# A change to a kernel

A Trainium2 kernel in raw Bass. Each change is traced through the code before it is run; then its result is given, and at the end why.

## The inputs

From the reference program:

~~~python
D_MODEL = 1024
BATCH = 1
SEQ = 256
DEPTH = 2
CHUNK = 64
N_A_LAYERS = max(1, DEPTH // 2)
N_B_LAYERS = DEPTH - N_A_LAYERS
N_HEADS = 16
HEAD_DIM = D_MODEL // N_HEADS
Q_BLOCK = 128
CONV_K = 31
N_EXPERTS = 16
N_GROUPS = 4
EXPERTS_PER_GROUP = N_EXPERTS // N_GROUPS
TOP_K = 2
D_EXPERT = D_MODEL
MOE_BLOCK = 256
ALPHA = (2.0 * DEPTH) ** 0.25
BETA = (8.0 * DEPTH) ** -0.25
LN_EPS = 1e-5
kernel_name = "yoco_conformer_fox_grouped_moe_deepnorm"
_drawn_inputs = setup_inputs
def setup_inputs(seed: int = 0) -> dict:
    key = jax.random.key(seed)
    ks = jax.random.split(key, 32)
    D, H, F, E = D_MODEL, N_HEADS, D_EXPERT, N_EXPERTS
    f32 = jnp.float32
    def nrm(i, shape, scale):
        return jax.random.normal(ks[i], shape, f32) * scale
    w_kvf = jnp.concatenate([
        nrm(20, (D, D), D ** -0.5),
        nrm(21, (D, D), BETA * D ** -0.5),
        nrm(22, (D, H), 0.1 * D ** -0.5)], axis=1)
    return {
        "x": nrm(0, (BATCH, SEQ, D), 1.0),
        "c": nrm(1, (BATCH, D), 1.0),
        "w_ada": nrm(2, (DEPTH, D, 6 * D), 0.1 * D ** -0.5),
        "b_ada": nrm(3, (DEPTH, 6 * D), 0.01),
        "ln_mix_g": 1.0 + nrm(4, (DEPTH, D), 0.02),
        "ln_mix_b": nrm(5, (DEPTH, D), 0.02),
        "ln_ffn_g": 1.0 + nrm(6, (DEPTH, D), 0.02),
        "ln_ffn_b": nrm(7, (DEPTH, D), 0.02),
        "w_pw1": nrm(8, (N_A_LAYERS, D, 2 * D), D ** -0.5),
        "b_pw1": nrm(9, (N_A_LAYERS, 2 * D), 0.01),
        "w_dw": nrm(10, (N_A_LAYERS, CONV_K, 1, D), CONV_K ** -0.5),
        "b_dw": nrm(11, (N_A_LAYERS, D), 0.01),
        "conv_ln_g": 1.0 + nrm(12, (N_A_LAYERS, D), 0.02),
        "conv_ln_b": nrm(13, (N_A_LAYERS, D), 0.02),
        "w_pw2": nrm(14, (N_A_LAYERS, D, D), BETA * D ** -0.5),
        "b_pw2": nrm(15, (N_A_LAYERS, D), 0.01),
        "w_ada_kv": nrm(16, (D, 2 * D), 0.1 * D ** -0.5),
        "b_ada_kv": nrm(17, (2 * D,), 0.01),
        "w_kvf": w_kvf,
        "b_f": 1.0 + 4.0 * jax.random.uniform(ks[23], (H,), f32),
        "w_q": nrm(24, (N_B_LAYERS, D, D), D ** -0.5),
        "w_o": nrm(25, (N_B_LAYERS, D, D), BETA * D ** -0.5),
        "router_w": nrm(26, (D, E), D ** -0.5),
        "router_b": nrm(27, (E,), 0.01),
        "w_gate": nrm(28, (DEPTH, E, D, F), D ** -0.5),
        "w_up": nrm(29, (DEPTH, E, D, F), D ** -0.5),
        "w_down": nrm(30, (DEPTH, E, F, D), BETA * F ** -0.5),
    }
def setup_inputs(seed=0):
    import zlib
    import numpy as np
    out = dict(_drawn_inputs(seed))
    spreads = {}
    factors = {'b_pw1': 3.617, 'conv_ln_g': 3.615, 'b_ada_kv': 4.046}
    for name, (base, spread) in spreads.items():
        noise = np.random.default_rng([zlib.crc32(name.encode()), seed]).standard_normal(out[name].shape)
        drawn = base * np.exp(spread * noise) if base else spread * noise
        out[name] = __import__('jax').numpy.asarray(drawn.astype(out[name].dtype))
    for name, factor in factors.items():
        out[name] = (out[name] * factor).astype(out[name].dtype)
    return out
~~~

## The kernel

This version passes the check below. Parts that the changes do not touch are left out, as marked.

~~~python
import collections
import math
from contextlib import ExitStack
import concourse.bass as bass
from concourse import mybir
F32 = mybir.dt.float32
I32 = mybir.dt.int32
ALU = mybir.AluOpType
ACT = mybir.ActivationFunctionType
AX = mybir.AxisListType
P = 128
BANK = 512
SMALL = 32
LARGE = 64
# ... lines 15 to 17 left out
def trunk_kernel(nc, x, c, w_ada, b_ada, ln_mix_g, ln_mix_b, ln_ffn_g, ln_ffn_b,
# ... lines 19 to 21 left out
    DEPTH, E, D, F = w_gate.shape
    SEQ = x.shape[1]
    TAPS = w_dw.shape[1]
    HEADS = b_f.shape[0]
    HD = D // HEADS
    GROUPS, PER = 4, 4
    TT = SEQ // P
    KD = D // P
    KH = KD // 2
    HALF = D // 2
    PAD = TAPS - 1
    ALPHA = (2.0 * DEPTH) ** 0.25
    assert (D, F, TT, HD, E, DEPTH) == (1024, 1024, 2, 64, GROUPS * PER, 2)
    assert HALF == BANK and LARGE == 2 * SMALL and 2 * LARGE == P
# ... lines 36 to 39 left out
    ADA_G = 4
    L_ADA0_G0 = 0
    L_PW1 = L_ADA0_G0 + ADA_G
    L_ADA0_G1 = L_PW1 + 4
    L_ADA0_G2 = L_ADA0_G1 + ADA_G
    L_ADAKV = L_ADA0_G2 + ADA_G
    L_PW2 = L_ADAKV + ADA_G
    L_MOE0 = L_PW2 + 2
# ... lines 48 to 56 stand in the diff
    EXTRA = 2
    PARTED = RING + 1
    def layer_of(i):
        return next((l for l, first in enumerate((L_MOE0, L_MOE1)) if first <= i < first + 6 * E), None)
# ... lines 61 to 68 stand in the diff
        l = layer_of(i)
        if i in (L_ADA0_G2, L_ADA0_G2 + ADA_G):
            waiting.rotate(ADA_G)
        if i == L_MOE0:
            waiting = collections.deque(sorted(waiting, key=lambda s: passed_on.index(last_in[s])))
        if l is not None and i == (L_MOE0, L_MOE1)[l] + RING:
# ... lines 75 to 77 left out
        if l is None:
# ... lines 79 to 81 left out
        home.append(s)
        earlier.append(None if i in opens else last_in.get(s))
        last_in[s] = i
        visits[s] += 1
        visit.append(visits[s])
# ... lines 87 to 90 left out
    wide_ada = [[w_ada[l, :, g * 2048:(g + 1) * 2048].rearrange("(p j k) f -> j p k f", j=ADA_G, k=2)
                 for g in range(3)] for l in range(DEPTH)]
    wide_kv = w_ada_kv.rearrange("(p j k) f -> j p k f", j=ADA_G, k=2)
# ... lines 94 to 104 left out
    with ctx:
        def sb(name, shape, dt=F32):
            return ctx.enter_context(nc.sbuf_tensor(name, shape, dt))
        def sem(name):
            return ctx.enter_context(nc.semaphore(name))
        def slot(index):
            return ring[:, home[index], :] if home[index] < RING else spare
        ring = sb("ring", [P, RING, KH * D])
        xs = sb("xs", [P, TT, D])
# ... lines 114 to 121 stand in the diff
        crep = sb("crep", [P, KD, 32])
        rw = sb("rw", [P, KD + 1, E])
        rbias = sb("rbias", [P, E])
        wf = sb("wf", [P, KD, HEADS])
        bf = sb("bf", [HEADS, 1])
        ident = sb("ident", [P, P])
        before = sb("before", [P, P])
        upto = sb("upto", [P, P])
        ones = sb("ones", [P, P])
# ... lines 131 to 141 left out
        ln_cols = [sb(f"ln_cols{l}", [P, 4, KD]) for l in range(DEPTH)]
        kv_cols = colv[:, 0, 0:16]
        cols = sb("cols", [P, 6, KD])
        TURNED_MODS = 0
# ... lines 146 to 161 left out
        gate_rows = modv[0][:, 0, :]
# ... lines 163 to 170 left out
        Xg = part(BANK)
        XT = part(KH * P, to="p (k c) -> p k c", k=KH)
        hh = part(BANK)
        hhT = part(KH * P)
        yb = part(BANK)
# ... lines 176 to 190 left out
        KT = part(KD * SEQ, to="p (k t) -> p k t", k=KD)
# ... lines 192 to 202 left out
        PAIRS = HEADS // 2
# ... lines 204 to 206 left out
        ltok, fq, rmax, nmax, rsum, rinv = (part(TT * HEADS, to="p (t h) -> p t h", t=TT) for _ in range(6))
        PS = ctx.enter_context(nc.psum_tensor("PS", [P, 8, BANK], F32))
        B_GATE, B_UP, B_Y, B_M = 4, 5, 6, 7
        GATE_BANK, UP_BANK, X_BANK, HT_BANK = 4, 5, 6, 7
        GWT_BANK, DOWN_BANK = GATE_BANK, UP_BANK
# ... lines 212 to 217 stand in the diff
        mods_zeroed = sem("mods_zeroed")
        mod0_in = sem("mod0_in")
        later_in = sem("later_in")
        router_in = sem("router_in")
        x_in = sem("x_in")
# ... lines 223 to 236 left out
        ada_done = sem("ada_done")
# ... lines 238 to 252 left out
        q_cols_turned = sem("q_cols_turned")
        q_cols_ready = sem("q_cols_ready")
# ... lines 255 to 310 left out
        k_done = sem("k_done")
        k_copied = sem("k_copied")
        v_done = sem("v_done")
# ... lines 314 to 335 left out
        DVE_STEPS = (("u", 0), ("conv", (0,), (1,), 2), ("u", 1), ("conv", (0,), (3,), 1), ("conv", (0, 1), (4, 1), 2),
                     ("u", 2), ("taps", None), ("conv", (0, 1), (6, 3), 11), ("u", 3), ("conv", (0, 1), (17, 14), 12), ("u", 4),
                     ("conv", (0, 1), (29, 26), 2), ("conv", (1, 2), (28, 1), 3), ("conv", (2, 3), (4, 1), 8), ("u", 5),
                     ("ada", 1, 0), ("conv", (2, 3), (12, 9), 12), ("u", 6), ("conv", (2, 3), (24, 21), 7),
                     ("conv", (3, 4), (28, 1), 3), ("ada", 2, 1), ("u", 7), ("conv", (4,), (4,), 27))
        SHIFTS = 7
        def shifted(n):
            tile = hT[:, :, :].rearrange("p k t -> p (k t)")
# ... lines 344 to 353 left out
        def _(sp):
            def load(index, source):
                if index in opens and home[index] == PARTED:
                    sp.wait_ge(residual_added, opens[index] + 1)
                    sp.wait_ge(routed, opens[index] + 1)
# ... lines 359 to 365 stand in the diff
                if home[index] == PARTED:
                    for half in range(2):
                        sp.dma_start(parted[half].rearrange("p (k f) -> p k f", k=2),
                                     source[:, 2 * half:2 * half + 2, :]).then_inc(landed[PARTED], 16)
                    return
                sp.dma_start(slot(index).rearrange("p (k f) -> p k f", k=source.shape[1]),
                             source).then_inc(landed[home[index]], 16)
            def load_wide(index, w):
                for j in range(ADA_G):
                    load(index + j, w[j])
# ... lines 376 to 383 left out
            sp.dma_start(cact[:, :], c.rearrange("o (p k) -> (o p) k", p=P)).then_inc(c_in, 16)
            load_wide(L_ADA0_G0, wide_ada[0][0])
            load_wide(L_PW1, wide_pw1)
            load_wide(L_ADA0_G1, wide_ada[0][1])
            load_wide(L_ADA0_G2, wide_ada[0][2])
            load_wide(L_ADAKV, wide_kv)
            load_pair(L_PW2, pw2_h)
            load_experts(L_MOE0, 0)
# ... lines 392 to 399 stand in the diff
        @block.gpsimd
        def _(pool):
            pool.memset(modv[0][:, :, :], 0.0).then_inc(mods_zeroed, 1)
            pool.memset(modv[1][:, :, :], 0.0).then_inc(mods_zeroed, 1)
            pool.memset(modkv[:, :, :], 0.0).then_inc(mods_zeroed, 1)
# ... lines 405 to 408 left out
            pool.memset(ones[:, :], 1.0).then_inc(consts, 1)
# ... lines 410 to 467 left out
            def free_tiles(l):
                pool.wait_ge(routed, l + 1)
                with pool.Fori(0, E) as e:
                    blocks = pool.value_load(blocks_i[0:1, bass.ds(e, 1)], min_val=1, max_val=SEQ // SMALL)
                    pool.reg_add(passes, passes, (blocks + 1) // 2)
                    for signal, tiles in ((half_done, 2), (gate_up_done, 2), (half_down, 1), (down_done, 1)):
                        pool.wait_ge(signal, passes)
                        pool.sem_inc(tile_free, tiles)
# ... lines 476 to 481 left out
        def _(act):
# ... lines 483 to 494 left out
            act.activation(cact[:, :], cact[:, :], ACT.Silu).then_inc(c_acted, 1)
            turned = [0]
            norms = [0]
            def take_hT(dst, scale, shift, base, done, banks=(0, 2)):
                for b in banks:
# ... lines 500 to 504 left out
                    last.then_inc(done, 1)
            def take_row(l):
                act.wait_ge(row_spread, l + 1)
                act.activation(gate_row.rearrange("s (h k p) -> s h k p", h=2, k=KH),
                               PS[:, 4:6, :].rearrange("s h (p k) -> s h k p", k=KH), ACT.Copy).then_inc(row_copied, 1)
# ... lines 510 to 516 left out
            def moe(l):
# ... lines 518 to 529 left out
                def take_x(n):
                    act.wait_ge(X_summed, n + l)
                    act.activation(Xg, PS[:, X_BANK, :], ACT.Copy).then_inc(X_copied, 1)
                def large():
# ... lines 534 to 538 left out
                    act.activation(hhT, PS[:, HT_BANK, :], ACT.Copy).then_inc(hhT_copied, 1)
                    act.reg_add(n_act, n_act, 1)
                def small():
# ... lines 542 to 546 left out
                    act.activation(hhT[:, 0:KH * LARGE], PS[:, HT_BANK, 0:KH * LARGE], ACT.Copy).then_inc(hhT_copied, 1)
# ... lines 548 to 584 left out
            def take_shifted(n):
# ... lines 586 to 588 left out
                act.activation(shifted(n), PS[:, 1 + n % 3, 0:SHIFTED], ACT.Copy).then_inc(shift_copied, 1)
# ... lines 590 to 605 left out
            for k in range(KD):
                act.wait_ge(cnorm_ready, k + 1)
                act.activation(hT[:, k, :], CV[:, k, :], ACT.Silu, bias=colv[:, k, ROW_LNB:ROW_LNB + 1],
# ... lines 609 to 612 left out
            moe(0)
            layer_norm_root()
            act.wait_ge(cols_ready, 2)
            take_hT(hT, RES_SCALE, RES_SHIFT, 4, hT_copied)
            for b in (0, 2):
                act.activation(hTq[:, 2 * b:2 * b + 2, :], PS[:, 4 + b, :].rearrange("p (k t) -> p k t", k=2),
                               ACT.Copy).then_inc(hTq_copied, 1)
            turned[0] += 1
            act.wait_ge(q_cols_ready, 1)
            for b in (0, 2):
                for k in (2 * b, 2 * b + 1):
                    last = act.activation(hTq[:, k, :], hTq[:, k, :], ACT.Identity, scale=cols[:, Q_SCALE, k:k + 1],
                                          bias=cols[:, Q_SHIFT, k:k + 1])
                last.then_inc(hTq_ready, 1)
            for b in range(4):
                act.wait_ge(k_done, 1)
                act.activation(KT[:, 2 * b:2 * b + 2, :], PS[:, b, :].rearrange("p (k t) -> p k t", k=2),
                               ACT.Copy).then_inc(k_copied, 1)
            act.wait_ge(fz_ready, 1)
            act.activation(fe[0:HEADS, :], fe[0:HEADS, :], ACT.Exp, scale=-1.0).then_inc(fe_ready, 1)
            act.wait_ge(fe_ready, 1)
            act.activation(fe[0:HEADS, :], fe[0:HEADS, :], ACT.Ln, bias=ones[0:HEADS, 0:1]).then_inc(fln_ready, 1)
            for b in range(2):
                act.wait_ge(q_done, 1)
                act.activation(QT[:, 2 * b:2 * b + 2, :], PS[:, 4 + b, :].rearrange("p (k t) -> p k t", k=2),
                               ACT.Copy, scale=float(HD) ** -0.5).then_inc(q_copied, 1)
# ... lines 639 to 650 left out
            def take_o(i):
                act.wait_ge(o_done, i + 1)
                act.activation(hT[:, i, :], PS[:, 0, 0:SEQ], ACT.Copy).then_inc(o_copied, 1)
            for i in range(PAIRS + 2):
                if i >= 2:
                    take_o(i - 2)
                if i < PAIRS:
                    probs(i)
            act.wait_ge(o_copied, PAIRS)
# ... lines 660 to 662 left out
            for i, rows in enumerate((g_out, b_out)):
                one_root(i)
                act.wait_ge(spread, 1 + i)
                act.activation(rows, PS[:, 4 + 2 * i:6 + 2 * i, :].rearrange("p b n -> p (b n)"),
                               ACT.Copy).then_inc(out_rows, 1)
# ... lines 668 to 672 left out
        def _(pe):
            def quarter(index, k, n):
                if home[index] == PARTED:
                    return parted[k // 2][:, (k % 2) * D:(k % 2 + 1) * D]
                return slot(index).rearrange("p (k f) -> p k f", k=n)[:, k, :]
            def arrived(index):
                pe.wait_ge(landed[home[index]], (32 if home[index] == PARTED else 16) * visit[index])
            owed = [0]
            def behind(ins):
                if owed[0]:
                    ins.then_inc(half_free, owed[0])
                    owed[0] = 0
            def ada_load(index, j, bank):
                arrived(index + j)
                for kk in range(2):
                    k = 2 * j + kk
                    for q in range(4):
                        last = pe.matmul(PS[32 * q:32 * q + 32, bank, :], crep[:, k, :],
                                         quarter(index + j, kk, 2)[:, q * BANK:(q + 1) * BANK],
                                         start=(k == 0), stop=(k == KD - 1), tile_position=(0, 32 * q))
                        if kk == q == 0:
                            behind(last)
                if j < ADA_G - 1:
                    last.then_inc(half_free, 1)
                else:
                    last.then_inc(ada_done, 1)
                    owed[0] = 1
            def ada(index, bank):
                for j in range(ADA_G):
                    ada_load(index, j, bank)
            def spread_ln(r, bank):
                pe.wait_ge(rows_in, 32)
                for i in range(2):
                    last = pe.matmul(PS[:, bank + i, :], ones[32 * r:32 * r + 1, :],
                                     lnrows[32 * r:32 * r + 1, i * BANK:(i + 1) * BANK], start=True, stop=True)
# ... lines 708 to 713 left out
            def spread_gate(l):
                for i in range(2):
                    r, v = mod_row(modv[l], 2)(i)
                    last = pe.matmul(PS[:, 4 + i, :], ones[r:r + 1, :], v, start=True, stop=True)
                    if i == 0:
                        behind(last)
                last.then_inc(row_spread, 1)
            def turn_mod(tile, groups, at, bank=7):
                for i, g in enumerate(groups):
                    for kk in range(KH):
                        o = at + 16 * i + 4 * kk
                        last = pe.matmul(PS[:, bank, o:o + 4], tile[:, g, kk:BANK:KH], ident[:, 0:P:32],
                                         start=True, stop=True, skip_group_check=True)
                        if i == kk == 0:
                            behind(last)
                return last
            hs_turned = [0]
            def turn_h(base=0):
                n = hs_turned[0]
                for t in range(TT):
                    pe.wait_ge(h_ready, 2 * n + t + 1)
                    for b in range(4):
                        for k in (2 * b, 2 * b + 1):
                            last = pe.transpose(PS[:, base + b, (k % 2) * SEQ + t * P:(k % 2) * SEQ + (t + 1) * P],
                                                hs[:, t, k * P:(k + 1) * P], ident[:, :])
                            if t == k == 0:
                                behind(last)
                        if t == TT - 1:
# ... lines 742 to 765 stand in the diff
                    if kk == 0:
                        arrived(index + h)
                    for f in range(KD):
                        last = pe.matmul(PS[:, banks + f // 2, (f % 2) * SEQ:(f % 2 + 1) * SEQ],
                                         quarter(index + h, kk, KH)[:, f * P:(f + 1) * P], hT[:, k, :],
                                         start=(k == 0 and f % 2 == 0), stop=(k == KD - 1),
                                         skip_group_check=True)
                        if f == 0:
                            behind(last)
                    if k == KH - 1:
                        last.then_inc(half_free, 1)
                if k == KD - 1:
                    last.then_inc(done, 1)
                    owed[0] = 1
            def columns_and_turn(l):
                if l == 0:
                    ada_load(L_ADAKV, 1, 6)
                    ada_load(L_ADAKV, 2, 6)
                    turn_mod(modv[l], (1,), TURNED_MODS)
                else:
                    ada(L_ADA1_G2, 6)
                    turn_mod(modv[l], (1,), TURNED_MODS)
                    pe.wait_ge(ada_added, 7)
                turn_mod(modv[l], (2,), TURNED_MODS + 16).then_inc(cols_done, 1)
                turn_h()
            def moe(index, l):
                weights = rw[:, :, :].rearrange("p k e -> p (k e)")
                for r in range(2):
                    for strip in range(4):
                        k = 2 * strip + r
                        last = pe.matmul(PS[32 * strip:32 * strip + 32, B_UP, 0:SEQ], weights[:, k * E:k * E + 32],
                                         hT[:, k, :], start=(r == 0), stop=(r == 1),
                                         tile_position=(0, 32 * strip), skip_group_check=True)
# ... lines 799 to 804 left out
                def residual(b):
                    t, h = divmod(b, 2)
# ... lines 807 to 832 left out
                def sum_x(n):
                    pe.wait_ge(G_built, n + l)
                    for t in range(TT):
                        for h in range(2):
                            last = pe.matmul(PS[LARGE * h:LARGE * (h + 1), X_BANK, :], G[:, t, :],
                                             hs[:, t, h * HALF:(h + 1) * HALF], start=(t == 0), stop=(t == TT - 1),
                                             tile_position=(0, LARGE * h), skip_group_check=True)
# ... lines 840 to 862 left out
                def large(load):
                    n = pe.snap(n_pe) + 1
                    def product(tile, h, bank, signal):
                        arrived(tile)
                        for kk in range(KH):
                            for half in range(2):
                                last = pe.matmul(PS[LARGE * half:LARGE * (half + 1), bank, :],
                                                 XT[:, kk, LARGE * h:LARGE * (h + 1)], columns(tile, kk, half),
                                                 start=(h == 0 and kk == 0), stop=(h == 1 and kk == KH - 1),
                                                 tile_position=(0, LARGE * half), skip_group_check=True)
# ... lines 873 to 889 left out
                    for h in range(2):
                        arrived(load + 4 + h)
                        for kk in range(KH):
                            for half in range(2):
                                last = pe.matmul(PS[LARGE * half:LARGE * (half + 1), DOWN_BANK, :],
# ... lines 895 to 897 left out
                                                 tile_position=(0, LARGE * half), skip_group_check=True)
# ... lines 899 to 901 left out
                def small(load):
                    n = pe.snap(n_pe) + 1
                    pe.wait_ge(XT_copied, n + l)
                    for h in range(2):
                        arrived(load + 2 * h)
                        arrived(load + 2 * h + 1)
                        for kk in range(KH):
                            for strip in range(4):
                                last = pe.matmul(PS[SMALL * strip:SMALL * (strip + 1), GATE_BANK, :],
# ... lines 911 to 913 left out
                                                 tile_position=(0, SMALL * strip), skip_group_check=True)
# ... lines 915 to 928 left out
                    for h in range(2):
                        arrived(load + 4 + h)
                        for kk in range(KH):
                            for half in range(2):
                                strip = 2 * half + kk % 2
                                last = pe.matmul(PS[SMALL * strip:SMALL * (strip + 1), DOWN_BANK, :],
# ... lines 935 to 937 left out
                                                 tile_position=(0, SMALL * strip), skip_group_check=True)
# ... lines 939 to 941 left out
                first = pe.snap(n_pe) + 1
# ... lines 943 to 951 left out
                for e in range(E):
# ... lines 953 to 958 left out
                    if l == 0 and e == E // 2 - 1:
                        turn_mod(modkv, (0,), TURNED_MODS, HT_BANK).then_inc(kv_cols_done, 1)
# ... lines 961 to 988 left out
            def spread_taps():
                pe.wait_ge(cols_copied, 1)
                for q in range(4):
                    for s in range(4):
                        of_shift = colv[:, :, s:TAPS:4]
                        last = pe.matmul(PS[32 * s:32 * s + 32, 3, 64 * q:64 * (q + 1)].rearrange("p (k m) -> p k m", k=KD)[:, :, 0:of_shift.shape[2]],
                                         ident[:, 32 * q:32 * q + 32], of_shift, start=True, stop=True,
                                         tile_position=(0, 32 * s), skip_group_check=True)
# ... lines 997 to 1001 left out
            turn_mod(modv[0], (0,), TURNED_MODS, 1).then_inc(in_cols_turned, 1)
# ... lines 1003 to 1059 left out
            def conv_fours(i):
# ... lines 1061 to 1063 left out
                for m in range(FOURS):
                    for q in range(4):
                        last = pe.matmul(PS[32 * q:32 * q + 32, f, 0:SEQ], stacks(i)[:, q, m, :],
                                         shifted(4 * i + q)[:, 4 * m:4 * m + SEQ], start=(m == 0), stop=(m == FOURS - 1),
                                         tile_position=(0, 32 * q), skip_group_check=True)
# ... lines 1069 to 1087 left out
            for t in range(TT):
                for q in range(2):
                    r = 32 * (2 * t + q)
                    last = pe.matmul(PS[:, 2 * t + q, :], ones[r:r + 1, :], brow[r:r + 1, q * BANK:(q + 1) * BANK],
# ... lines 1092 to 1097 left out
            ada_load(L_ADAKV, 0, 6)
            pe.wait_ge(router_in, ROUTER)
            pe.wait_ge(cen_ready, KD)
            pe.wait_ge(csd_ready, 1)
            spread_gate(0)
            project(L_PW2, 0, y_ready, z_ready, begun=True)
# ... lines 1104 to 1119 stand in the diff
                    behind(last)
            last.then_inc(f_done, 1)
            pe.wait_ge(v_copied, 4)
            pe.wait_ge(hTq_ready, 4)
            project_T(L_WQ, 4, q_done, hTq, range(KH))
# ... lines 1125 to 1129 left out
            project_T(L_WQ, 4, q_done, hTq, range(KH, KH + 1))
            pe.wait_ge(ltok_copied, 1)
            pe.matmul(PS[:, 1, 0:HEADS], upto[:, :], ltok[:, 0, :], start=True, stop=True)
            pe.matmul(PS[:, 1, HEADS:2 * HEADS], ones[:, :], ltok[:, 0, :], start=True, stop=False)
            pe.matmul(PS[:, 1, HEADS:2 * HEADS], upto[:, :], ltok[:, 1, :], start=False, stop=True)
            for r in (0, HD):
                fc = PS[r:r + HEADS, 2, :]
                for n in range(2):
                    pe.matmul(fc[:, n * P:(n + 1) * P], ltok[:, 0, :], upto[:, :], start=True, stop=True,
                              tile_position=(0, r), skip_group_check=True)
                pe.matmul(fc[:, 2 * P:3 * P], ltok[:, 0, :], ones[:, :], start=True, stop=False,
                          tile_position=(0, r), skip_group_check=True)
                last = pe.matmul(fc[:, 2 * P:3 * P], ltok[:, 1, :], upto[:, :], start=False, stop=True,
                                 tile_position=(0, r), skip_group_check=True)
# ... lines 1144 to 1150 stand in the diff
                else:
                    pe.wait_ge((q_copied, q_scaled)[i], 2)
                banks = [4 + 2 * (i % 2) + s for s in range(2)]
                for s, b in enumerate(banks):
                    r, h = HD * s, 2 * i + s
                    (pe.matmul(PS[:, b, 0:3 * P], ident[r:r + HEADS, r + h:r + h + 1].to_broadcast([HEADS, P]),
                                     nfc[r:r + HEADS, :], start=True, stop=False, skip_group_check=True))
                for b in banks:
# ... lines 1159 to 1161 left out
                for t in range(TT):
                    o, n = (0, P, 3 * P)[t], (t + 1) * P
                    for s, b in enumerate(banks):
                        r = HD * s
                        last = pe.matmul(PS[:, b, o:o + n], QT[r:r + HD, i, t * P:(t + 1) * P], KT[r:r + HD, i, 0:n],
# ... lines 1167 to 1177 left out
            def weigh(i):
# ... lines 1179 to 1181 left out
                for n in range(2):
                    for s in range(2):
                        r, h = HD * s, 2 * i + s
                        last = pe.matmul(PS[r:r + HD, 0, n * P:2 * P], V[:, n, h * HD:(h + 1) * HD],
                                         PRT[s][:, 2 * n * P:(2 + n) * P], start=(n == 0), stop=(n == 1),
                                         tile_position=(0, r), skip_group_check=True)
                last.then_inc(o_done, 1)
            for i in range(PAIRS + 2):
                if i < PAIRS:
# ... lines 1191 to 1204 stand in the diff
            project(L_WO, 0, y_ready)
            columns_and_turn(1)
            moe(L_MOE1, 1)
            spread_ln(2, 4)
            spread_ln(3, 6)
        @block.vector
        def _(dve):
            chain = [0]
            def link(ins):
                chain[0] += 1
                ins.then_inc(dchain, 1)
                dve.wait_ge(dchain, chain[0])
            hT_turned, adas, norms, ys = [0], [0], [0], [0]
            def add_ada(tile, g, bank):
                adas[0] += 1
# ... lines 1220 to 1225 stand in the diff
                return hs[:, t, :].rearrange("s (h k p) -> s h k p", h=2, k=KH)
            def y_banks(t):
                return PS[:, 2 * t:2 * t + 2, :].rearrange("p b n -> p (b n)")
            def add_residual(source):
                dve.wait_ge(row_copied, ys[0] // 2 + 1)
# ... lines 1231 to 1233 left out
                for t in range(TT):
                    last = dve.tensor_tensor(chunks(t), by_chunk(y_banks(t)), row, ALU.mult)
                link(last)
                for t in range(TT):
                    for x, r in source(t):
                        last = dve.scalar_tensor_tensor(out=r, in0=x, scalar=ALPHA, in1=r, op0=ALU.mult, op1=ALU.add)
                link(last)
            def normalise_rows(source, in_order, finish, ada_next=None):
                for t in range(TT):
                    for q in range(2):
                        last = dve.bn_stats(stats[:, t, q, :], source(t)[:, q * BANK:(q + 1) * BANK])
                    link(last)
                    link(dve.bn_aggr(mv[:, t, :], stats[:, t, :, :].rearrange("p q s -> p (q s)")))
                    dve.sem_inc(ln_var, 1)
                if ada_next is not None:
                    add_ada(*ada_next, 6)
# ... lines 1250 to 1254 left out
            def to_xn(t, row):
                dve.tensor_scalar(chunks(t), row, mv[:, t, 0:1], rstd[:, t:t + 1],
                                  ALU.subtract, ALU.mult).then_inc(h_ready, 1)
            def of_half(a):
                return a.rearrange("p (h k) -> p h k", h=2)
            def affine(scale, shift, ln, s, b):
                g, o = ln[:, 0, :], ln[:, 1, :]
                dve.tensor_tensor(of_half(cols[:, scale, :]), g.rearrange("p (h k) -> p h k", h=2), s, ALU.mult)
                link(dve.tensor_tensor(of_half(cols[:, shift, :]), o.rearrange("p (h k) -> p h k", h=2), s, ALU.mult))
                return dve.tensor_tensor(of_half(cols[:, shift, :]), of_half(cols[:, shift, :]), b, ALU.add)
            def turned(tile, at, q):
                return tile[:, at:at + 16].rearrange("p (k q) -> p k q", q=4)[:, :, q:q + 2].rearrange("p k h -> p h k")
            def moe_columns(l):
                dve.wait_ge(cols_done, l + 1)
                dve.wait_ge(ln_cols_in, 16 * 4 * DEPTH)
                dve.tensor_scalar(cols[:, RES_SCALE:RES_SHIFT + 1, :], ln_cols[l][:, 0:2, :],
                                  ALPHA, None, ALU.mult)
                mods = PS[:, 7, TURNED_MODS:TURNED_MODS + 32]
                link(affine(SCALE, SHIFT, ln_cols[l][:, 0:2, :], turned(mods, 16, 0), turned(mods, 0, 2)))
                dve.sem_inc(cols_ready, 1)
            def attention_columns():
# ... lines 1276 to 1284 stand in the diff
                    for k in (2 * b, 2 * b + 1):
                        last = dve.tensor_scalar(hTq[:, k, :], hTq[:, k, :], cols[:, Q_SCALE, k:k + 1],
                                                 cols[:, Q_SHIFT, k:k + 1], ALU.mult, ALU.add)
                    last.then_inc(hTq_ready, 1)
            def take_hT(dst, scale, shift, base, done, banks=(1, 3)):
                for b in banks:
                    dve.wait_ge(h_turned, 4 * hT_turned[0] + b + 1)
                    for i in range(2):
                        k = 2 * b + i
                        last = dve.tensor_scalar(dst[:, k, :], PS[:, base + b, i * SEQ:(i + 1) * SEQ],
                                                 cols[:, scale, k:k + 1], cols[:, shift, k:k + 1], ALU.mult, ALU.add)
                    last.then_inc(done, 1)
            def is_among(sel, values, ahead, most, n):
# ... lines 1298 to 1301 left out
                dve.tensor_tensor(cmp[:, :, :, 0:n], ge, order[:, :, 0:n].unsqueeze(1).to_broadcast([P, g, n, n]), ALU.mult)
                link(dve.tensor_tensor(cmp[:, :, :, n:2 * n], ge.rearrange("p g i j -> p g j i"),
                                       order[:, :, n:2 * n].unsqueeze(1).to_broadcast([P, g, n, n]), ALU.mult))
                link(dve.tensor_reduce(ahead, cmp, AX.X, ALU.add))
                link(dve.scalar_tensor_tensor(out=sel, in0=ahead, scalar=-float(most), in1=nlater[:, 0:g, :],
                                              op0=ALU.add, op1=ALU.is_lt))
            def moe(l):
                moe_columns(l)
                take_hT(hT, SCALE, SHIFT, 0, hT_copied)
# ... lines 1311 to 1319 left out
                link(dve.tensor_tensor(r_p[:, :, :], lg, rbias[:, :].unsqueeze(1).to_broadcast([P, TT, E]), ALU.add))
# ... lines 1321 to 1324 left out
                link(dve.tensor_reduce(r_s[:, :], r_ex[:, :, :], AX.X, ALU.add))
# ... lines 1326 to 1335 left out
                dve.tensor_tensor(selg, selg, gb, ALU.mult).then_inc(sel_ready, 1)
# ... lines 1337 to 1362 left out
                dve.sem_inc(routed, 1)
# ... lines 1364 to 1374 left out
                def take_xT(n):
                    dve.wait_ge(X_turned, n + l)
                    dve.tensor_tensor(slots_by_half(XT), slots_by_half(PS[:, X_BANK, :].rearrange("p (k c) -> p k c", k=KH)),
                                      column(SCALE), ALU.mult).then_inc(x_scaled, 1)
                    dve.wait_ge(x_scaled, n + l)
                    dve.tensor_tensor(slots_by_half(XT), slots_by_half(XT), column(SHIFT), ALU.add).then_inc(XT_copied, 1)
                def take_y(n):
                    dve.wait_ge(down_done, n)
                    dve.tensor_tensor(yb, PS[:, DOWN_BANK, :], gate_rows, ALU.mult).then_inc(yb_copied, 1)
# ... lines 1384 to 1386 left out
                def large(e, start, next_e, next_start):
# ... lines 1388 to 1392 left out
                    dve.tensor_tensor(hh, hh, PS[:, UP_BANK, :], ALU.mult).then_inc(hh_ready, 1)
# ... lines 1394 to 1397 left out
                def small(e, start):
# ... lines 1399 to 1402 left out
                    dve.tensor_tensor(hh[64:P, :], hh[64:P, :], PS[64:P, GATE_BANK, :], ALU.mult).then_inc(hh_ready, 1)
# ... lines 1404 to 1424 left out
                else:
                    experts(0, E // 2)
                    dve.wait_ge(kv_cols_done, 1)
                    dve.tensor_copy(kv_cols[:, :], PS[:, HT_BANK, TURNED_MODS:TURNED_MODS + 16]).then_inc(kv_cols_copied, 1)
# ... lines 1429 to 1436 left out
            dve.tensor_copy(crep[:, :, :], cact[:, :].unsqueeze(2).to_broadcast([P, KD, 32])).then_inc(c_spread, 1)
# ... lines 1438 to 1446 left out
            dve.sem_inc(in_cols_copied, 1)
# ... lines 1448 to 1457 left out
            for step, f, *taps in DVE_STEPS:
                if step == "u":
                    dve.wait_ge(sig_ready, f + 1)
                    dve.scalar_tensor_tensor(out=U[:, f, PAD:PAD + SEQ], in0=PS[:, f, 0:SEQ],
                                             scalar=colv[:, f, ROW_BA:ROW_BA + 1], in1=SG[:, f % 2, :],
                                             op0=ALU.add, op1=ALU.mult).then_inc(u_ready, 1)
# ... lines 1464 to 1474 left out
                first, count = taps
                for i in range(count):
                    for fc, j0 in zip(f, first):
# ... lines 1478 to 1482 left out
                        ins = dve.scalar_tensor_tensor(out=CV[:, fc, :], in0=U[:, fc, j:j + SEQ],
                                                       scalar=colv[:, fc, j:j + 1], in1=CV[:, fc, :],
                                                       op0=ALU.mult, op1=ALU.add)
# ... lines 1486 to 1499 left out
            for k in range(KD):
                dve.tensor_tensor(CV[:, k, :], CV[:, k, :], crstd, ALU.mult).then_inc(cnorm_ready, 1)
# ... lines 1502 to 1506 left out
            dve.wait_ge(y_ready, ys[0])
            normalise_rows(y_banks, by_chunk, to_xn)
            take_hT(hT, RES_SCALE, RES_SHIFT, 4, hT_copied)
            for b in (1, 3):
# ... lines 1511 to 1516 stand in the diff
                                         by_chunk(g_rows), ALU.mult)
            link(last)
            for t in range(TT):
# ... lines 1520 to 1526 stand in the diff
                    dve.tensor_copy(V[:, t, q * BANK:(q + 1) * BANK], PS[:, 4 + 2 * t + q, :]).then_inc(v_copied, 1)
            dve.wait_ge(f_done, 1)
            link(dve.tensor_scalar(fz[0:HEADS, :], PS[0:HEADS, 0, 0:SEQ], bf[:, 0:1], None, ALU.add))
            link(dve.tensor_scalar(fe[0:HEADS, :], fz[0:HEADS, :], -1.0, None, ALU.mult))
# ... lines 1531 to 1537 left out
            for r in (0, HD):
                dve.tensor_scalar(nfc[r:r + HEADS, :], PS[r:r + HEADS, 2, 0:3 * P], -1.0, None, ALU.mult)
            link(dve.tensor_copy(fq, PS[:, 1, 0:TT * HEADS].rearrange("p (t h) -> p t h", t=TT)))
            dve.sem_inc(fcum_copied, 1)
            for b in (2, 3):
                dve.wait_ge(q_done, 1)
                dve.tensor_scalar(QT[:, 2 * b:2 * b + 2, :], PS[:, 4 + b, :].rearrange("p (k t) -> p k t", k=2),
                                  float(HD) ** -0.5, None, ALU.mult).then_inc(q_scaled, 1)
            def row_max(i):
# ... lines 1547 to 1551 left out
                link(dve.tensor_tensor(rmax[:, :, pair], rmax[:, :, pair], fq[:, :, pair], ALU.add))
                dve.tensor_tensor(nmax[:, :, pair], fq[:, :, pair], rmax[:, :, pair], ALU.subtract).then_inc(nmax_ready, 1)
            def normalise(i):
# ... lines 1555 to 1557 left out
                for t in range(TT):
                    p = PR[:, i % 2, :, (0, P)[t]:(P, 3 * P)[t]]
                    last = dve.tensor_tensor(p, p, rinv[:, t, 2 * i:2 * i + 2].unsqueeze(2).to_broadcast([P, 2, (t + 1) * P]),
                                             ALU.mult)
                last.then_inc(p_ready, 1)
            def copy_pT(i):
                dve.wait_ge(p_turned, i + 1)
                if i >= 1:
                    dve.wait_ge(o_done, i)
# ... lines 1567 to 1572 stand in the diff
                if 1 <= i <= PAIRS:
# ... lines 1574 to 1580 stand in the diff
            ys[0] += 1
            dve.wait_ge(y_ready, ys[0])
            def to_out(t, row):
                dve.wait_ge(out_rows, 1)
                dve.scalar_tensor_tensor(out=xs[:, t, :], in0=row, scalar=mv[:, t, 0:1], in1=g_out,
                                         op0=ALU.subtract, op1=ALU.mult).then_inc(out_scaled, 1)
                dve.wait_ge(out_scaled, t + 1)
                dve.wait_ge(out_rows, 2)
                dve.scalar_tensor_tensor(out=xs[:, t, :], in0=xs[:, t, :], scalar=rstd[:, t:t + 1], in1=b_out,
                                         op0=ALU.mult, op1=ALU.add).then_inc(x_done, 1)
# ... lines 1591 to 1611 left out
~~~

## The check

Each version is built for the chip and then run in the instruction-level simulator with its race detector on. The run must end, and the outputs must be finite and agree with the reference within bounds. A version can fail by a data race, a semaphore race, a deadlock, NaN or inf, wrong values, a read of memory that it has not written, or a refusal by the build. The simulator fills memory that was never written with NaN and refuses most reads of bytes that still belong to an earlier tile.

## Change 1, to the kernel above

~~~diff
--- before.py
+++ after.py
@@ -48,9 +48,9 @@
     L_WK = L_MOE0 + 6 * E
     L_ADA1_G0 = L_WK + 2
     L_WV = L_ADA1_G0 + ADA_G
-    L_WQ = L_WV + 2
-    L_ADA1_G1 = L_WQ + 2
-    L_WO = L_ADA1_G1 + ADA_G
+    L_ADA1_G1 = L_WV + 2
+    L_WQ = L_ADA1_G1 + ADA_G
+    L_WO = L_WQ + 2
     L_ADA1_G2 = L_WO + 2
     L_MOE1 = L_ADA1_G2 + ADA_G
     LOADS = L_MOE1 + 6 * E
@@ -61,8 +61,9 @@
     def tiles(first, n):
         return list(range(first, first + n))
     passed_on = (tiles(L_ADA0_G0, ADA_G) + tiles(L_ADA0_G1, 2 * ADA_G) + tiles(L_PW1, 4) + tiles(L_ADAKV, 1)
-                 + tiles(L_PW2, 2) + tiles(L_ADAKV + 1, ADA_G - 1) + tiles(L_WK, 1) + tiles(L_ADA1_G0, ADA_G)
-                 + tiles(L_WK + 1, 1) + tiles(L_WV, L_MOE1 - L_WV))
+                 + tiles(L_PW2, 2) + tiles(L_ADAKV + 1, ADA_G - 1) + tiles(L_WK, 2) + tiles(L_WV, 2)
+                 + tiles(L_WQ, L_MOE1 - L_WQ))
+    summed_by_dve = tiles(L_ADA1_G0, ADA_G) + tiles(L_ADA1_G1, ADA_G)
     home, earlier, visit, opens = [], [], [], {}
     waiting, last_in, visits = collections.deque(range(RING)), {}, collections.Counter()
     for i in range(LOADS):
@@ -114,8 +115,10 @@
         hs = sb("hs", [P, TT, D])
         work = sb("work", [P, 7168 + KD * SEQ])
         hT = work[:, 7168:7168 + KD * SEQ].rearrange("p (k t) -> p k t", k=KD)
-        modv = [sb(f"modv{l}", [P, 3, BANK]) for l in range(DEPTH)]
-        modkv = sb("modkv", [P, 1, BANK])
+        mods0 = sb("mods0", [P, 4, BANK])
+        modv = [mods0[:, 0:3, :], sb("modv1", [P, 3, BANK])]
+        modkv = mods0[:, 3:4, :]
+        mod_sums = mods0[:, :, :].rearrange("p g n -> p (g n)")
         lnrows = sb("lnrows", [P, D])
         colv = sb("colv", [P, KD, NROWS])
         cact = sb("cact", [P, KD])
@@ -212,6 +215,8 @@
         GATE_ROWS = (4, 7)
         landed = [sem(f"landed{i}") for i in range(RING + EXTRA)]
         half_free = sem("half_free")
+        sums_taken = sem("sums_taken")
+        mods_summed = sem("mods_summed")
         consts = sem("consts")
         colrows_in = sem("colrows_in")
         c_in = sem("c_in")
@@ -359,7 +364,9 @@
                 elif index in opens:
                     sp.wait_ge(logits_done, opens[index] + 1)
                 elif earlier[index] is not None:
-                    if layer_of(earlier[index]) is None:
+                    if earlier[index] in summed_by_dve:
+                        sp.wait_ge(sums_taken, summed_by_dve.index(earlier[index]) + 1)
+                    elif layer_of(earlier[index]) is None:
                         sp.wait_ge(half_free, passed_on.index(earlier[index]) + 1)
                     else:
                         sp.wait_ge(tile_free, sum(layer_of(i) is not None for i in range(earlier[index] + 1)))
@@ -392,8 +399,8 @@
             load_pair(L_WK, wk_h)
             load_wide(L_ADA1_G0, wide_ada[1][0])
             load_pair(L_WV, wv_h)
+            load_wide(L_ADA1_G1, wide_ada[1][1])
             load_pair(L_WQ, wq_h)
-            load_wide(L_ADA1_G1, wide_ada[1][1])
             load_pair(L_WO, wo_h)
             load_wide(L_ADA1_G2, wide_ada[1][2])
             load_experts(L_MOE1, 1)
@@ -742,24 +749,31 @@
                             last.then_inc(h_turned, 1)
                 hs_turned[0] += 1
                 pe.wait_ge(hT_copied, 4 * (n + 1))
-            def project(index, banks, done, chunk_ready=None, begun=False):
-                for h in range(2):
-                    arrived(index + h)
-                    for kk in range(KH):
-                        k = KH * h + kk
-                        if chunk_ready is not None:
-                            pe.wait_ge(chunk_ready, k + 1)
-                        for t in range(TT):
-                            for q in range(2):
-                                last = pe.matmul(PS[:, banks + 2 * t + q, :], hT[:, k, t * P:(t + 1) * P],
-                                                 quarter(index + h, kk, KH)[:, q * BANK:(q + 1) * BANK],
-                                                 start=(k == 0 and not begun), stop=(k == KD - 1))
-                                if k == t == q == 0:
-                                    behind(last)
-                    if h == 0:
+            def project(index, banks, done, chunk_ready=None, begun=False, chunks=range(KD)):
+                for k in chunks:
+                    h, kk = divmod(k, KH)
+                    if kk == 0:
+                        arrived(index + h)
+                    if chunk_ready is not None:
+                        pe.wait_ge(chunk_ready, k + 1)
+                    for t in range(TT):
+                        for q in range(2):
+                            last = pe.matmul(PS[:, banks + 2 * t + q, :], hT[:, k, t * P:(t + 1) * P],
+                                             quarter(index + h, kk, KH)[:, q * BANK:(q + 1) * BANK],
+                                             start=(k == 0 and not begun), stop=(k == KD - 1))
+                            if t == q == 0:
+                                behind(last)
+                    if k == KH - 1:
                         last.then_inc(half_free, 1)
-                last.then_inc(done, 1)
-                owed[0] = 1
+                    if k == KD - 1:
+                        last.then_inc(done, 1)
+                        owed[0] = 1
+            def sum_mods(n, bank):
+                pe.wait_ge(mods_summed, n + 1)
+                for q in range(4):
+                    last = pe.matmul(PS[32 * q:32 * q + 32, bank, :], ones[:, 0:32], mods0[:, q, :], start=True, stop=True,
+                                     tile_position=(0, 32 * q))
+                last.then_inc(ada_done, 1)
             def project_T(index, banks, done, hT, chunks=range(KD)):
                 for k in chunks:
                     h, kk = divmod(k, KH)
@@ -1104,16 +1118,15 @@
             columns_and_turn(0)
             moe(L_MOE0, 0)
             turn_h(4)
-            project_T(L_WK, 0, k_done, hT, range(KH))
+            project_T(L_WK, 0, k_done, hT)
             pe.wait_ge(hTq_copied, 4)
-            ada(L_ADA1_G0, 4)
-            project_T(L_WK, 0, k_done, hT, range(KH, KH + 2))
+            project(L_WV, 4, v_done, chunks=range(1))
+            pe.wait_ge(k_copied, 4)
+            sum_mods(0, 1)
+            project(L_WV, 4, v_done, chunks=range(1, 3))
             pe.wait_ge(ada_added, 5)
-            turn_mod(modv[1], (0,), TURNED_MODS, 5).then_inc(q_cols_turned, 1)
-            project_T(L_WK, 0, k_done, hT, range(KH + 2, KD))
-            pe.wait_ge(q_cols_ready, 1)
-            project(L_WV, 4, v_done)
-            pe.wait_ge(k_copied, 4)
+            turn_mod(modv[1], (0,), TURNED_MODS, 3).then_inc(q_cols_turned, 1)
+            project(L_WV, 4, v_done, chunks=range(3, KD))
             for k in range(KD):
                 last = pe.matmul(PS[0:HEADS, 0, 0:SEQ], wf[:, k, :], hT[:, k, :], start=(k == 0), stop=(k == KD - 1))
                 if k == 0:
@@ -1144,7 +1157,7 @@
             last.then_inc(fcum_done, 1)
             project_T(L_WQ, 4, q_done, hTq, range(KH + 1, KD))
             pe.wait_ge(fcum_copied, 1)
-            ada_load(L_ADA1_G1, 0, 1)
+            sum_mods(1, 1)
             def scores(i):
                 if i >= 2:
                     pe.wait_ge(exp_done, i - 1)
@@ -1191,14 +1204,8 @@
                     scores(i)
                 if i >= 2:
                     weigh(i - 2)
-                if i == PAIRS:
-                    ada_load(L_ADA1_G1, 2, 1)
                 if 1 <= i <= PAIRS:
                     turn_probs(i - 1)
-                if i == 1:
-                    ada_load(L_ADA1_G1, 1, 1)
-                if i == PAIRS:
-                    ada_load(L_ADA1_G1, 3, 1)
             pe.wait_ge(ada_added, 6)
             spread_gate(1)
             pe.wait_ge(o_copied, PAIRS)
@@ -1220,6 +1227,21 @@
                 dve.wait_ge(ada_done, adas[0])
                 dve.scalar_tensor_tensor(out=tile[:, g, :], in0=tile[:, g, :], scalar=plus1[:, g:g + 1],
                                          in1=PS[:, bank, :], op0=ALU.add, op1=ALU.add).then_inc(ada_added, 1)
+            taken = [0]
+            def sum_ada(first, tiles):
+                for j in tiles:
+                    dve.wait_ge(landed[home[first + j]], 16 * visit[first + j])
+                    for kk in range(2):
+                        k = 2 * j + kk
+                        w = slot(first + j).rearrange("p (k f) -> p k f", k=2)[:, kk, :]
+                        if k == 0:
+                            link(dve.tensor_scalar(mod_sums, w, cact[:, 0:1], None, ALU.mult))
+                        else:
+                            link(dve.scalar_tensor_tensor(out=mod_sums, in0=w, scalar=cact[:, k:k + 1], in1=mod_sums,
+                                                          op0=ALU.mult, op1=ALU.add))
+                    dve.sem_inc(sums_taken, 1)
+                    if j == ADA_G - 1:
+                        dve.sem_inc(mods_summed, 1)
             def by_chunk(a):
                 return a.rearrange("s (h p k) -> s h k p", h=2, k=KH)
             def chunks(t):
@@ -1276,9 +1298,8 @@
                 link(affine(RES_SCALE, RES_SHIFT, ln_cols[0][:, 2:4, :], turned(kv_cols, 0, 2), turned(kv_cols, 0, 0)))
                 dve.sem_inc(cols_ready, 1)
             def query_columns():
-                add_ada(modv[1], 0, 4)
                 dve.wait_ge(q_cols_turned, 1)
-                mods = PS[:, 5, :]
+                mods = PS[:, 3, :]
                 link(affine(Q_SCALE, Q_SHIFT, ln_cols[0][:, 2:4, :], turned(mods, TURNED_MODS, 2), turned(mods, TURNED_MODS, 0)))
                 dve.sem_inc(q_cols_ready, 1)
                 for b in (1, 3):
@@ -1511,6 +1532,7 @@
                 dve.tensor_copy(hTq[:, 2 * b:2 * b + 2, :],
                                 PS[:, 4 + b, :].rearrange("p (k t) -> p k t", k=2)).then_inc(hTq_copied, 1)
             hT_turned[0] += 1
+            sum_ada(L_ADA1_G0, range(ADA_G))
             dve.wait_ge(ffn_rows_in, 32)
             for t in range(TT):
                 last = dve.tensor_tensor(xs[:, t, :].rearrange("s (h k p) -> s h k p", h=2, k=KH), chunks(t),
@@ -1520,7 +1542,10 @@
                 last = dve.tensor_tensor(xs[:, t, :].rearrange("s (h k p) -> s h k p", h=2, k=KH),
                                          xs[:, t, :].rearrange("s (h k p) -> s h k p", h=2, k=KH), by_chunk(b_rows), ALU.add)
             link(last)
+            add_ada(modv[1], 0, 1)
+            sum_ada(L_ADA1_G1, range(1))
             query_columns()
+            sum_ada(L_ADA1_G1, range(1, ADA_G))
             for t in range(TT):
                 for q in range(2):
                     dve.wait_ge(v_done, 1)
@@ -1567,6 +1592,7 @@
                 for s in range(2):
                     last = dve.tensor_copy(PRT[s], PS[:, 2 + s, 0:3 * P])
                 last.then_inc(pT_copied, 1)
+            add_ada(modv[1], 1, 1)
             for i in range(PAIRS + 2):
                 if i >= 2:
                     copy_pT(i - 2)
@@ -1574,7 +1600,6 @@
                     normalise(i - 1)
                 if i < PAIRS:
                     row_max(i)
-            add_ada(modv[1], 1, 1)
             add_residual(lambda t: [(xs[:, t, :], hs[:, t, :])])
             normalise_rows(lambda t: hs[:, t, :], lambda a: a.rearrange("s (h k p) -> s h k p", h=2, k=KH), to_xn, (modv[1], 2))
             moe(1)
~~~

### Trace

1. The diff, in order.
 - Load numbering: L_ADA1_G1 moves before L_WQ, and the SP issue order follows it.
 - `passed_on` drops the eight layer-1 G0/G1 tiles, and `summed_by_dve` takes them.
 - `modv[0]` and `modkv` become views of `mods0` [P,4,512]; `mod_sums` covers all of it.
 - New semaphores are `sums_taken` and `mods_summed`. SP waits on `sums_taken` for slots that held those eight tiles.
 - `project` gains `chunks`, and `sum_mods(n, bank)` is added on PE.
 - The PE stretch after `turn_h(4)` is reordered: K, V chunk 0, wait `k_copied`, `sum_mods(0, 1)`, V chunks 1-2, the turn into bank 3, then V chunks 3-7.
 - `ada_load(L_ADA1_G1, 0, 1)` becomes `sum_mods(1, 1)`, and the other three ada_loads leave the attention loop.
 - DVE gains `sum_ada`. `query_columns` loses its `add_ada` and reads bank 3. The two `add_ada` calls move and read bank 1.
 - No hunk touches the ACT block.

2. Space and views. Before, the tiles took 2 x 3 x 512 x 4 = 12288 bytes plus 2048. Now they take 8192 + 6144 = 14336, the same total. Slices of `mods0` keep the shapes [P,3,512] and [P,1,512], so `modv[0][:, :, :]` and `modkv[:, :, :]` still index properly.

3. Does the DVE sum compute the same modulation? The row index is p*8 + 2j + kk, and `cact[:, k]` with k = 2j+kk matches `c.rearrange("o (p k)...")`. The trip j=0, kk=0 writes all 2048 columns; the next (k=1) accumulates, as does k=7 at the last. Each op passes `link`, so the same-engine read-after-write is covered by `dchain`. PE then computes `ones[:, 0:32]`.T @ `mods0[:, q, :]` into partitions 32q..32q+31, which gives 32 equal rows as `crep` did. The values agree.

4. Does `mod_sums` overwrite something alive? `modkv` was turned in the middle of MoE 0 and copied to `kv_cols`. `gate_rows` is read by DVE in `take_y` of layer 0, earlier on the same queue and with `link` waits on `dchain` in between. The printed PE turns of `modv[0]` precede MoE 0. Other aliases of `mods0` may stand in left-out lines, so nothing is claimed of them. The G1 sum overwrites the G0 sum only after `add_ada(modv[1], 0, 1)` has waited for `ada_done` 5, which is raised by the last `sum_mods(0, 1)` matmul. MATMULs complete in program order, as the Trainium skill's TensorE page states, so all four reads are over.

5. Slot release. `sum_ada` waits for `16 * visit`, and `dve.sem_inc(sums_taken, 1)` follows a link, so the slot has been fully read. SP waits for index + 1, from 1 to 8, in the DVE's order. The value of RING is in left-out lines. The `half_free` order is WK0, WK1, WV0, WV1, WQ0, WQ1, WO, G2. WK1's owed increment comes behind the first V matmul. WQ1's used to ride on the removed `ada_load`. `sum_mods` has no `behind`, so among the printed lines it rides on `spread_gate(1)`, before `project(L_WO, ...)`. That is later but in the right order.

6. Counts on ada semaphores. Four groups precede (three of layer 0, and kv). `sum_mods(0)` makes `ada_done` 5, `sum_mods(1)` makes 6 and G2 makes 7. DVE calls `add_ada` in that order, so `pe.wait_ge(ada_added, 5)` and `6` fit.

7. PSUM banks. K fills banks 0-3, V fills 4-7. Bank 1 may be rewritten only after the K copies, hence the moved `pe.wait_ge(k_copied, 4)`. Bank 3 is read in `query_columns`, and `pe.wait_ge(hTq_ready, 4)` stands before later PE users of it. The question left is whether the moved wait can be met at its new place.

8. Who raises `k_copied`? The ACT loop is the printed source: `for b in range(4): act.wait_ge(k_done, 1)`, then a copy with `.then_inc(k_copied, 1)`. It gives exactly four. What stands before it on ACT? After the two hTq copies comes `act.wait_ge(q_cols_ready, 1)`, then the in-place `Identity` scaling of `hTq`, and only then the K copies. ACT waits in program order, and this order is unchanged.

9. Who raises `q_cols_ready`? The DVE, in `query_columns`: `dve.wait_ge(q_cols_turned, 1)`, the `affine`, then `dve.sem_inc(q_cols_ready, 1)`. Before that call the DVE now runs `add_ada(modv[1], 0, 1)`, which waits for `ada_done` 5.

10. Who raises those? On PE:
 - `project(L_WV, 4, v_done, chunks=range(1))`
 - `pe.wait_ge(k_copied, 4)`
 - `sum_mods(0, 1)`, which gives `ada_done` 5
 - V chunks 1 and 2, then `pe.wait_ge(ada_added, 5)`
 - `turn_mod(modv[1], (0,), TURNED_MODS, 3).then_inc(q_cols_turned, 1)`

 Both `ada_done` 5 and `q_cols_turned` lie behind the wait for `k_copied` 4.

11. Values when the engines stop: PE has finished K and V chunk 0 and waits with `k_copied` at 0. ACT has copied its hTq halves and waits with `q_cols_ready` at 0. DVE has summed G0, raised `mods_summed` to 1, done the `xs` row work, and waits in `add_ada` with `ada_done` at 4. The cycle is PE on `k_copied`, ACT on `q_cols_ready`, DVE on `ada_done`, PE again.

12. Could another increment break it? `k_copied` would have to come from another engine, but the four ACT copies already cover all eight chunks of `KT` and make the full count of 4. A `q_cols_ready` raised earlier would make the query scaling read columns not yet computed, and the printed code raises it only after `affine`. In the version before, PE ran `turn_mod` and `pe.wait_ge(q_cols_ready, 1)` ahead of `pe.wait_ge(k_copied, 4)`, so ACT's order was harmless. The move closes the loop.

13. Weighing. The sum arithmetic, ada counts and printed bank uses hold. Unseen aliases of `mods0` and the ring size stay open, but neither is needed for the finding. The cycle of steps 8-11 depends on no schedule and comes before any output is written. The forecast is a deadlock between the K copies and the query columns.

Verdict before the run: it deadlocks (chance of passing: 3 in 100).

### Result

The version deadlocked.

~~~text
DeadlockException: Deadlock detected!
simulate(): machine quiescent with 20 timeline(s) still parked — deadlock:
  core 0 I-320: parked on SemWait { wait: SyncWait { sync_type: semaphore, id: 110, ant_name: Some("half_free"), wait_mode: sem_ge_imm, wait_value: Some(25), wait_reg: None }, receive_overhead_ns: 0 }
  core 0 I-5192: parked on SemWait { wait: SyncWait { sync_type: semaphore, id: 210, ant_name: Some("k_copied"), wait_mode: sem_ge_imm, wait_value: Some(4), wait_reg: None }, receive_overhead_ns: 12 }
  core 0 I-654: parked on SemWait { wait: SyncWait { sync_type: semaphore, id: 189, ant_name: Some("routed"), wait_mode: sem_ge_imm, wait_value: Some(2), wait_reg: None }, receive_overhead_ns: 8 }
  core 0 I-939: parked on SemWait { wait: SyncWait { sync_type: semaphore, id: 152, ant_name: Some("q_cols_ready"), wait_mode: sem_ge_imm, wait_value: Some(1), wait_reg: None }, receive_overhead_ns: 8 }
[cut]
~~~

## Trying a fix

Steps 8 to 11 found this cycle: I-5192 is PE's moved wait for `k_copied` 4, and I-939 is ACT's for `q_cols_ready` 1. I-320, SP on `half_free` 25, awaits WV0's release and is downstream. The DVE's line is likely among those cut.

~~~diff
--- before.py
+++ after.py
@@ -218,4 +218,5 @@
         sums_taken = sem("sums_taken")
         mods_summed = sem("mods_summed")
+        ffn_rows_used = sem("ffn_rows_used")
         consts = sem("consts")
         colrows_in = sem("colrows_in")
@@ -626,4 +627,9 @@
                                ACT.Copy).then_inc(hTq_copied, 1)
             turned[0] += 1
+            act.wait_ge(ffn_rows_used, 1)
+            for b in range(4):
+                act.wait_ge(k_done, 1)
+                act.activation(KT[:, 2 * b:2 * b + 2, :], PS[:, b, :].rearrange("p (k t) -> p k t", k=2),
+                               ACT.Copy).then_inc(k_copied, 1)
             act.wait_ge(q_cols_ready, 1)
             for b in (0, 2):
@@ -632,8 +638,4 @@
                                           bias=cols[:, Q_SHIFT, k:k + 1])
                 last.then_inc(hTq_ready, 1)
-            for b in range(4):
-                act.wait_ge(k_done, 1)
-                act.activation(KT[:, 2 * b:2 * b + 2, :], PS[:, b, :].rearrange("p (k t) -> p k t", k=2),
-                               ACT.Copy).then_inc(k_copied, 1)
             act.wait_ge(fz_ready, 1)
             act.activation(fe[0:HEADS, :], fe[0:HEADS, :], ACT.Exp, scale=-1.0).then_inc(fe_ready, 1)
@@ -1543,4 +1545,5 @@
                                          xs[:, t, :].rearrange("s (h k p) -> s h k p", h=2, k=KH), by_chunk(b_rows), ALU.add)
             link(last)
+            dve.sem_inc(ffn_rows_used, 1)
             add_ada(modv[1], 0, 1)
             sum_ada(L_ADA1_G1, range(1))
~~~

The K copies now need only `k_done` and the DVE's finished row work, so `k_copied` reaches 4 before any query column exists. The new semaphore keeps the old order between reads of `g_rows` and `b_rows` and writes to `KT`, whose places are left out and may overlap. It costs one semaphore. The remaining risk is a slot wait or a race in the later `sum_ada` calls that the deadlock hid. Chance of passing: 72 in 100.

The patched version passed the check.

The pass confirms that the K copies ahead of `act.wait_ge(q_cols_ready, 1)` break the cycle; the patched version was not run on a chip. The fault is cured. The wait on `ffn_rows_used` adds order that the cycle did not call for: it rests on a guess that `KT` may overlap `g_rows` or `b_rows`. In the kernel before, the K copies stood behind `q_cols_ready` and so behind the same row work; whether this order is needed rests on left-out lines.

## Why change 1 failed

Each engine meets its own waits in program order, and the code puts these in a ring, so no schedule can satisfy them. In the kernel before, ACT's order was the same. PE's turn and its wait for `q_cols_ready` preceded the `k_copied` wait, which protected it. A chip would hang too, because these waits are unsatisfiable dependencies, the first cause of kernel hangs that the Trainium skill's hang page lists (not run).

The trace in hindsight. The forecast was right. Steps 8 to 10 decided it by following `k_copied` to ACT, `q_cols_ready` to DVE, and `ada_done` 5 with `q_cols_turned` back to PE. Recounted: 14336 bytes before and after, four ada groups ahead of `sum_mods(0, 1)`, and four K copies. Step 11's DVE state, with `ada_done` at 4, is inferred, since the printed message omits that wait. Step 4 left aliases of `mods0` open and step 5 left RING open, both on left-out lines. The patched version keeps `mods0` and the `sum_ada` waits unchanged, and its pass settles those doubts for the simulator only.

To carry over. When a wait is moved earlier on one engine, list what the engine raising that semaphore waits for before the increment, and check that none of it now depends on instructions behind the moved wait.
